# A change to a kernel

A Trainium2 kernel in raw Bass. Each change is traced through the code before it is run; then its result is given, and at the end why.

## The inputs

From the reference program:

~~~python
D_MODEL = 1024
BATCH = 1
SEQ = 128
DEPTH = 2
DEC_BATCH = 1
DEC_SEQ = 256
PAST_LEN = 128
GRID_W = 64
N_EVEN = (DEPTH + 1) // 2
N_ODD = DEPTH // 2
CONV_DIM = 512
CONV_K = 3
POOL_WINDOWS = (2, 4, 8, 16)
N_POOL = 4
POOL_DIM = 512
POOL_GROUP = POOL_DIM // N_POOL
EVEN_IN = 3 * CONV_DIM + POOL_DIM
EVEN_MIX = CONV_DIM + POOL_DIM
N_HEADS = 8
QK_NOPE = 128
QK_ROPE = 64
QK_HEAD = QK_NOPE + QK_ROPE
V_DIM = 128
Q_RANK = 384
KV_RANK = 256
ROPE_THETA = 10000.0
Q_BLOCK = 128
FNET_GROUPS = 4
FNET_GROUP_DIM = 64
FNET_DIM = FNET_GROUPS * FNET_GROUP_DIM
ODD_IN = Q_RANK + KV_RANK + QK_ROPE + FNET_DIM
ODD_MIX = N_HEADS * V_DIM + FNET_DIM
D_FF = 2816
N_EXPERTS = 8
TOP_K = 2
D_FF_EXPERT = 1792
ALPHA = (2 * DEPTH) ** 0.25
BETA = (8 * DEPTH) ** -0.25
LN_EPS = 1e-5
RMS_EPS = 1e-6
kernel_name = "hybrid_diffusion_prefix_trunk_step"
~~~

The reference program's inputs, by name, type and shape:

~~~text
x_prompt: float32 [1, 128, 1024]
x_sample: float32 [1, 256, 1024]
cache_ckv: float32 [1, 1, 128, 256]
cache_kpe: float32 [1, 1, 128, 64]
c: float32 [1, 1024]
c_ctx: float32 [1024]
ada_w: float32 [2, 1024, 6144]
ada_b: float32 [2, 6144]
ln_g: float32 [2, 2, 1024]
ln_b: float32 [2, 2, 1024]
ev_w_in: float32 [1, 1024, 2048]
ev_conv_w: float32 [1, 3, 512]
ev_pool_w: float32 [1, 4, 128, 128]
ev_pool_scale: float32 [1, 512]
ev_w_out: float32 [1, 1024, 1024]
ffn_w_gate: float32 [1, 1024, 2816]
ffn_w_up: float32 [1, 1024, 2816]
ffn_w_down: float32 [1, 2816, 1024]
od_w_in: float32 [1, 1024, 960]
od_q_norm: float32 [1, 384]
od_kv_norm: float32 [1, 256]
od_w_q_b: float32 [1, 384, 1536]
od_w_kv_b: float32 [1, 256, 2048]
od_fnet_w: float32 [1, 256, 256]
od_w_out: float32 [1, 1280, 1024]
moe_router: float32 [1, 1024, 8]
moe_w_gate: float32 [1, 8, 1024, 1792]
moe_w_up: float32 [1, 8, 1024, 1792]
moe_w_down: float32 [1, 8, 1792, 1024]
~~~

## The kernel

This version passes the check below. Parts that the changes do not touch are left out, as marked.

~~~python
from contextlib import ExitStack
import numpy as np
import concourse.bass as bass
from concourse import mybir
F32 = mybir.dt.float32
F32R = mybir.dt.float32r
I32 = mybir.dt.int32
ALU = mybir.AluOpType
ACT = mybir.ActivationFunctionType
AX = mybir.AxisListType
P = 128
D = 1024
KD = D // P
SEQ, DEC, PAST = 128, 256, 128
TOK = SEQ + DEC
NG = TOK // P
DEPTH = 2
# ... lines 18 to 24 left out
QR, KVR = 384, 256
# ... lines 26 to 28 left out
NE = 8
# ... lines 30 to 34 left out
SLOT = 6144
PANEL = SLOT // KD
NPANEL = 6 * D // PANEL
# ... lines 38 to 44 left out
    at, out = 0, {}
# ... lines 46 to 91 left out
        at = 0
# ... lines 93 to 103 left out
        n, at = self.n, self.n % RING
# ... lines 105 to 110 left out
class Ring:
    def __init__(self):
        self.landed, self.used, self.units = [0] * 4, [0] * 4, {}
    def unit(self, name, slot, dmas):
        before = self.used[slot]
        self.landed[slot] += 16 * dmas
        self.used[slot] += 1
        self.units[name] = (slot, self.landed[slot], before)
# ... lines 119 to 125 left out
def plan():
    r = Ring()
    for p in range(NPANEL):
        r.unit(("ada", p), p % 4, 1)
    for t in range(4):
# ... lines 131 to 148 stand in the diff
RING = 6
PIECE = 1024
PAIR_DMAS = 3 + 3 + 2 + 2
def build(nc, x_prompt, x_sample, cache_ckv, cache_kpe, c, c_ctx, ada_w, ada_b, ln_g, ln_b, ev_w_in, ev_conv_w,
          ev_pool_w, ev_pool_scale, ev_w_out, ffn_w_gate, ffn_w_up, ffn_w_down, od_w_in, od_q_norm, od_kv_norm,
          od_w_q_b, od_w_kv_b, od_fnet_w, od_w_out, moe_router, moe_w_gate, moe_w_up, moe_w_down,
          base_rows, odd_rows, dft_rows, pool_inv, y_prompt, y_sample, new_ckv, new_kpe):
    ctx = ExitStack()
    with ctx:
# ... lines 158 to 161 left out
        gate_rows = nc.dram_tensor("gate_rows", (DEPTH, 4, D), F32, kind="Internal").ap()
        WR = sb("ring", [P, 4, SLOT])
# ... lines 164 to 169 left out
        GB = sb("gate_rows", [P, 2, D])
        LG = sb("ln_gain", [P, D])
        LB = sb("ln_bias", [P, D])
        T = sb("temp", [P, D])
        CST = sb("constants", [P, BASE_ROWS.shape[1]])
        MT = sb("mod_cols", [P, DEPTH, 6 * KD, 2])
        ROWS = sb("rows", [NROWS, P])
        BROWS = sb("mod_bias_rows", [DEPTH * 6 * KD, P])
        COLS = sb("cols", [P, NROWS])
# ... lines 179 to 181 left out
        GS = sb("gate_stage", [KD, 4, P])
# ... lines 183 to 186 left out
        PS = ctx.enter_context(nc.psum_tensor("ps", [P, 8, 512], F32))
# ... lines 188 to 190 left out
        ident = cst("ident")
# ... lines 192 to 198 left out
        ZW, UW = SEQ + DEC + 4, SEQ + DEC + 32
        UX, UB, Z, UP, ICNT, SA, SBB, CV, MIX, PW = carve(
            4 * TOK, 4 * TOK, 4 * ZW, 4 * UW, 4 * TOK, UW, UW, ZW, 8 * TOK, 4 * P)
        r4 = lambda a, n: a.rearrange("p (a n) -> p a n", a=n)
        UX, UB, Z, UP, ICNT, MIX, PW = (r4(a, n) for a, n in
# ... lines 204 to 210 left out
        (U, KDUP, CK, QHT, CKT, KPT, OC, FNW, GT, AT) = carve(
            NG * ODD_IN, 4 * P, KVR, 3 * TOK, 2 * 512, 512, ODD_ROWS.shape[1], 2 * FD, 2 * TOK, 4992)
        DC = AT[:, 2304:2304 + DFT_ROWS.shape[1]]
        KVN = AT[:, 3600:3600 + KVR]
        U, KDUP, QHT, CKT, FNW, GT = (r4(a, n) for a, n in ((U, NG), (KDUP, 4), (QHT, 3), (CKT, 2), (FNW, 2), (GT, 2)))
# ... lines 216 to 230 left out
        used = [sem(f"used{s}") for s in range(4)]
# ... lines 232 to 251 left out
        ring, ring_before_ff, pair_base = plan()
# ... lines 253 to 259 left out
        E_FIRST = [pieces.take(2) for _ in range(4)]
        e_n, e_landed = pieces.n, list(pieces.landed)
        E_UNIT_LANDED = [32 if (r - e_n) % RING < 4 else 16 for r in range(RING)]
        def stream_piece(base_n, base_landed, per_unit, unit, c):
            at = (base_n + c) % RING
            return unit * RING + (base_n + c), at, unit * per_unit[at] + (base_landed[at] + per_unit[at])
        ff_piece = lambda unit, c: stream_piece(ff_n, ff_landed, FF_UNIT_LANDED, unit, c)
        e_piece = lambda unit, c: stream_piece(e_n, e_landed, E_UNIT_LANDED, unit, c)
# ... lines 268 to 274 stand in the diff
            return (0, 1) if qt == 0 else (1, 4)
        def slot(name):
            return WR[:, ring.units[name][0], :]
        def wait_unit(eng, name):
            sl, land, _ = ring.units[name]
            eng.wait_ge(landed[sl], land)
        def more_items(eng):
            eng.wait_ge(tab_ready, 1)
            return eng.value_load(TAB[0:1, 0:1], min_val=NE - 1, max_val=TABLE - 4)
# ... lines 284 to 286 left out
        def _(sp):
            def free(name):
                sl, _, before = ring.units[name]
                if before:
                    sp.wait_ge(used[sl], before)
            def panel(dst, src, n, k, name):
                sp.dma_start(dst[:, 0:k * n].rearrange("p (k n) -> p k n", k=k),
                             src.rearrange("(k p) n -> p k n", p=P)).then_inc(landed[ring.units[name][0]], 16)
            def load(name, src):
                free(name)
                rows, n = src.shape
                panel(slot(name), src, n, rows // P, name)
            def raw_free(n, more=0):
                if isinstance(n, int) and n < RING:
                    return
                sp.wait_ge(lo_done, n - (RING - 1) + more)
            def gate_up_piece(piece, gate, up, more=0):
# ... lines 304 to 306 left out
                sp.dma_start(dst[:, :, 0:UCOL], gate).then_inc(raw_in[at], 16)
                sp.dma_start(dst[:, :, UCOL:2 * UCOL], up).then_inc(raw_in[at], 16)
            def down_piece(piece, down, free=False):
# ... lines 310 to 312 left out
                sp.dma_start(RAW[:, at, :], down).then_inc(raw_in[at], 16)
# ... lines 314 to 321 left out
            def moe_gate_up(piece, e, u, c, more=0):
                one, rows, cols = bass.ds(e, 1), slice(2 * c * P, (2 * c + 2) * P), slice(u * UCOL, (u + 1) * UCOL)
                gate_up_piece(piece, moe_w_gate[0, one, rows, cols].rearrange("e (k p) n -> p (e k) n", p=P),
                              moe_w_up[0, one, rows, cols].rearrange("e (k p) n -> p (e k) n", p=P), more)
# ... lines 326 to 328 left out
            def moe_item(i, e, e_next):
                for u in range(UNITS_E):
                    for c in range(4):
                        last = u == UNITS_E - 1
                        moe_gate_up(e_piece(i * UNITS_E + u, c), e_next if last else e, 0 if last else u + 1, c,
# ... lines 334 to 336 left out
            def ada(n):
                l, p = divmod(n, NPANEL)
# ... lines 339 to 345 stand in the diff
                    sp.dma_start(X[:, 1:NG, :], x_sample[0].rearrange("(g p) d -> p g d", p=P)).then_inc(x_in, 16)
            for t in range(4):
# ... lines 348 to 358 stand in the diff
                    for c in range(4):
                        ff_gate_up(ff_piece(i * 2 + b, c), i * 2 + (b + 1), c)
                    ff_down(ff_piece(i * 2 + b, 4), i * 2 + b, 1)
# ... lines 362 to 375 stand in the diff
                sp.wait_ge(used[3], i + pair_base[1][3])
                two = bass.ds(i * 2, 2)
                for k in range(3):
                    sp.dma_start(WR[:, 3, 256 * k:256 * (k + 1)].rearrange("p (h c) -> p h c", h=2),
                                 qb[:, k, two, 0:NOPE]).then_inc(landed[3], 16)
                    sp.dma_start(WR[:, 3, 768 + P * k:768 + P * (k + 1)].rearrange("p (h c) -> p h c", h=2),
                                 qb[:, k, two, NOPE:NOPE + ROPE]).then_inc(landed[3], 16)
                for k in range(2):
                    sp.dma_start(WR[:, 3, 1152 + 256 * k:1408 + 256 * k].rearrange("p (h c) -> p h c", h=2),
# ... lines 385 to 390 stand in the diff
                e = sp.value_load(TAB[0:1, bass.ds(j + 2 + TABLE, 1)], min_val=0, max_val=NE - 1)
                e_next = sp.value_load(TAB[0:1, bass.ds(j + 3 + TABLE, 1)], min_val=0, max_val=NE - 1)
                moe_item(j + 1, e, e_next)
            for g in range(NG):
                sp.wait_ge(x_full, 3 * NG + 1) if g == 0 else sp.wait_ge(x_last, g)
                out = y_prompt[0] if g == 0 else y_sample[0, (g - 1) * P:g * P, :]
                sp.dma_start(out, X[:, g, :]).then_inc(out_done, 16)
            sp.wait_ge(out_done, 16 * NG)
            sp.wait_ge(kv_out, 32)
# ... lines 400 to 414 stand in the diff
            def gain_bias(done):
                pool.wait_ge(lnp_in, 48 * (done + 1))
                for g in range(NG if done < 2 * DEPTH - 1 else 1):
                    pool.wait_ge(ln_x, NG * done + g + 1)
                    if done < 2 * DEPTH - 1:
                        pool.wait_ge(xt_t, 2 * NG * (done + 1) + 2 * g + 2)
                    ch(pool.tensor_tensor(X[:, g, :], X[:, g, :], LG[:, :], ALU.mult))
# ... lines 422 to 428 stand in the diff
            for g, win in enumerate(WINDOWS):
                pool.wait_ge(u_act, g + 1)
                src, width, step, bufs = UP[:, g, :], UW, 1, (SA, SBB)
                while step < win:
                    width -= step
                    dst = bufs[0]
                    ch(pool.tensor_tensor(dst[:, 0:width], src[:, 0:width], src[:, step:step + width], ALU.add))
                    src, bufs, step = dst, (bufs[1], bufs[0]), step * 2
# ... lines 437 to 449 left out
            pool.dma_start(KVN, od_kv_norm[0].partition_broadcast(P)).then_inc(kvn_in, 16)
            pool.dma_start(FNW, od_fnet_w[0].rearrange("(k p) n -> p k n", p=P)).then_inc(fnw_in, 16)
# ... lines 452 to 458 stand in the diff
                g, b = divmod(p, 2)
                if p == 0:
                    pool.wait_ge(odu, 2 * NG)
                last = pool.tensor_copy(KDUP[:, g if g == 0 else g + 1, b * ROPE:(b + 1) * ROPE],
                                        U[:, g, QR + KVR:QR + KVR + ROPE])
            last.then_inc(kd_ready, 1)
            pool.wait_ge(odn, 2)
            pool.dma_start(new_ckv[0, 0], U[:, 0, QR:QR + KVR]).then_inc(kv_out, 16)
            pool.dma_start(new_kpe[0, 0], U[:, 0, QR + KVR:QR + KVR + ROPE]).then_inc(kv_out, 16)
            pool.wait_ge(xt_t, 4 * 2 * NG)
# ... lines 469 to 474 stand in the diff
        def _(act):
            act.dma_start(ROWS[19:27, :], c_ctx.rearrange("(t p) -> t p", p=P)).then_inc(rows_in, 16)
# ... lines 477 to 484 left out
            nc.scalar.activation(SC[:, :, :].rearrange("p k c -> p c k"),
                                 COLS[:, 19:35].rearrange("p (c k) -> p c k", c=2), ACT.Silu).then_inc(sc_ready, 1)
# ... lines 487 to 489 left out
            def sqrt_ln(n):
                for g in range(NG):
# ... lines 492 to 498 stand in the diff
                    act.wait_ge(xt_t, 2 * NG * st + q + 1)
                    for b in range(4):
                        k = half * 4 + b
                        last = nc.scalar.activation(HT[:, k, g * P:(g + 1) * P], PS[:, q, b * P:(b + 1) * P], ACT.Identity,
                                                    scale=MT[:, l, (3 * j + 1) * KD + k, cond:cond + 1],
                                                    bias=MT[:, l, 3 * j * KD + k, cond:cond + 1])
                    last.then_inc(ht_a, 1)
            modulate(0)
# ... lines 507 to 516 left out
            for g in range(NPOOL):
                act.wait_ge(pm_ps, g + 1)
                nc.scalar.activation(MIX[:, 4 + g, :], PS[:, 6 + g % 2, 0:TOK], ACT.Identity,
                                     scale=COLS[:, 12 + g:13 + g]).then_inc(mix_pool, 1)
# ... lines 521 to 532 left out
                nc.scalar.copy(HFS[:, b, 0, :], HF).then_inc(fh_hi, 1)
            act.wait_ge(ht_d, 2)
# ... lines 535 to 541 stand in the diff
            ff_hidden(0, 0)
            ff_hidden(1, 1)
# ... lines 544 to 552 left out
            for q in range(2 * NG):
                h, g = divmod(q, NG)
                act.wait_ge(odi_ps, q + 1)
                nc.scalar.copy(U[:, g, h * 480:(h + 1) * 480], PS[:, q, 0:480]).then_inc(odu, 1)
            act.wait_ge(odu, 2 * NG)
# ... lines 558 to 567 left out
            for q in range(6):
                act.wait_ge(odt_ps, q + 1)
# ... lines 570 to 595 left out
            for q in range(2 * NG):
                g, half = divmod(q, 2)
                act.wait_ge(hkt_ps, q + 1)
                nc.scalar.copy(HK[:, g, half * 512:(half + 1) * 512], PS[:, 1 + q, :]).then_inc(hk, 1)
# ... lines 600 to 607 left out
            def item(i, first):
                for u in range(UNITS_E):
# ... lines 610 to 618 left out
                    act.wait_ge(t_ps, v + 1)
                    nc.scalar.copy(EHS[:, 0, :], PS[:, 1, 0:UCOL]).then_inc(eht_hi, 1)
# ... lines 621 to 629 stand in the diff
                item(j + 1, False)
            y_out(more + 1)
            sqrt_ln(11)
        @block.vector
        def _(dve):
# ... lines 635 to 641 left out
            V.tensor_copy(COLS[:, :], PS[:, 0, 0:NROWS]).then_inc(cols_ready, 1)
            ch(V.tensor_copy(BCOLS[:, :], PS[:, 0, NROWS:NROWS + DEPTH * 6 * KD]))
            for l in range(DEPTH):
                for j in range(2):
# ... lines 646 to 652 stand in the diff
                    at = l * 6 * KD + p * k
                    dve.wait_ge(cols_t, n + 1)
                    V.tensor_tensor(MT[:, l, p * k:(p + 1) * k, :], PS[:, 7, 384:384 + 2 * k].rearrange("p (k c) -> p k c", c=2),
                                    BCOLS[:, at:at + k].unsqueeze(2).broadcast_to([P, k, 2]), ALU.add).then_inc(cols_done, 1)
                for n in group:
                    dve.wait_ge(mm_a, n + 1)
                    if n >= 2:
                        dve.wait_ge(cols_t, n - 1)
                    V.tensor_copy(STG[:, n % 2, 0:384], PS[0:2, 6, 0:384]).then_inc(st_a, 1)
                    if n > group[0]:
# ... lines 663 to 687 stand in the diff
                ch(V.reciprocal(r, r))
                ch(V.tensor_tensor(w, v, r, ALU.mult))
                ch(V.tensor_tensor(w, w, r, ALU.mult))
                ch(V.tensor_scalar(w, w, -0.5, 1.5, ALU.mult, ALU.add))
                ch(V.tensor_tensor(r, r, w, ALU.mult))
            def layer_norm(st, n_sd, y_of):
                dve.wait_ge(lnp_in, 48 * (st + 1))
                def residual(g):
                    x = X[:, g, :]
                    y = y_of(g)
                    if st:
                        dve.wait_ge(x_full, NG * (st - 1) + g + 1)
# ... lines 700 to 704 left out
                    V.tensor_scalar(SM[:, 2 * g:2 * g + 1], SM[:, 29 + 2 * g:30 + 2 * g], LN_EPS, None, ALU.add).then_inc(var_ready, 1)
                def normalise(g):
# ... lines 707 to 711 left out
                    if st == 2 * DEPTH - 1 and g:
                        dve.wait_ge(ln_x, NG * st + g + 1)
                        ch(V.tensor_tensor(x, x, LG[:, :], ALU.mult))
                        V.tensor_tensor(x, x, LB[:, :], ALU.add).then_inc(x_last, 1)
# ... lines 716 to 720 left out
            def y_psum(st):
                def y(g):
                    dve.wait_ge(y_ps, NG * st + g + 1)
                    return PS[:, 2 * g:2 * g + 2, :].rearrange("p a n -> p (a n)")
# ... lines 725 to 739 stand in the diff
                for tok, at, n in SEGZ:
                    last = V.tensor_tensor(Z[:, ct, at:at + n], PS[:, ct, tok:tok + n], UX[:, ct, tok:tok + n], ALU.mult)
                last.then_inc(u_dve, 1)
            dve.wait_ge(u_dve, 4)
            for ct in range(4):
                w = ZW - 2
                tap = lambda k: COLS[:, 4 * k + ct:4 * k + ct + 1]
                if ct:
                    dve.wait_ge(mix_conv, ct)
                ch(V.tensor_scalar(CV[:, 0:w], Z[:, ct, 0:w], tap(0), None, ALU.mult))
                ch(V.scalar_tensor_tensor(CV[:, 0:w], Z[:, ct, 1:1 + w], tap(1), CV[:, 0:w], ALU.mult, ALU.add))
                ch(V.scalar_tensor_tensor(CV[:, 0:w], Z[:, ct, 2:2 + w], tap(2), CV[:, 0:w], ALU.mult, ALU.add))
                for tok, at, n in SEGZ:
# ... lines 753 to 760 stand in the diff
                V.tensor_tensor(WS[:, at, 1, :], RAW[:, at, :], WS[:, at, 0, :].bitcast(F32), ALU.subtract)\
                    .then_inc(lo_done, 1)
            def ff_hidden(f, b):
# ... lines 764 to 767 left out
                V.tensor_tensor(HF, SIL, PS[:, 7, 0:TOK], ALU.mult).then_inc(ff_h, 1)
# ... lines 769 to 777 left out
            with dve.Fori(0, FF_ITERS) as i:
                for b in range(2):
                    for c in range(RING):
                        low(ff_piece(i * 2 + b, c))
                    ff_hidden(i * 4 + (2 + 2 * b), 0)
# ... lines 783 to 790 stand in the diff
            for g in range(NG):
                for b in range(FG):
                    at = 6 * (g * FG + b)
                    ch(V.bn_stats(T[:, at:at + 6], U[:, g, f0 + b * FGD:f0 + (b + 1) * FGD]))
                    ch(V.bn_aggr(T[:, 100 + at:102 + at], T[:, at:at + 6]))
            ch(V.tensor_scalar(SM[:, 64:67], SM[:, 40:43], 1.0 / QR, RMS_EPS, ALU.mult, ALU.add))
            ch(V.tensor_scalar(SM[:, 67:70], SM[:, 43:46], 1.0 / KVR, RMS_EPS, ALU.mult, ALU.add))
            V.tensor_scalar(SM[:, 70:82], T[:, 101:101 + 72:6], LN_EPS, None, ALU.add).then_inc(var_ready, 1)
# ... lines 799 to 802 left out
            last.then_inc(odn, 1)
            dve.wait_ge(kvn_in, 16)
            for g in range(NG):
                last = V.scalar_tensor_tensor(U[:, g, QR:QR + KVR], U[:, g, QR:QR + KVR], SM[:, 85 + g:86 + g], KVN,
                                              ALU.mult, ALU.mult)
            last.then_inc(odn, 1)
            for g in range(NG):
                for b in range(FG):
                    j = g * FG + b
                    part = U[:, g, f0 + b * FGD:f0 + (b + 1) * FGD]
# ... lines 813 to 818 stand in the diff
                V.tensor_tensor(x, T[:, 512:768], T[:, 768:1024], ALU.add).then_inc(signal, 1)
# ... lines 820 to 823 left out
            for q in range(4):
                j, seg = divmod(q, 2)
# ... lines 826 to 836 left out
            with dve.Fori(0, NH // 2) as i:
# ... lines 838 to 845 left out
                for cc in range(NC6 + 3):
                    if cc < NC6:
# ... lines 848 to 851 left out
                        V.tensor_scalar(nm, mx, -SCALE, None, ALU.mult).then_inc(nmax, 1)
                    if 1 <= cc <= NC6:
# ... lines 854 to 858 left out
                        V.tensor_scalar(PB[:, b % 2, 0:n], PB[:, b % 2, 0:n], SM[:, 110 + b % 2:111 + b % 2], None,
                                        ALU.mult).then_inc(p_ready, 1)
                    if cc >= 3:
# ... lines 862 to 864 left out
                        V.tensor_copy(HT[:, bass.ds(i * 2 + h, 1), qt * P:(qt + 1) * P],
# ... lines 866 to 871 stand in the diff
            take = lambda: MS[:, next(cut) + 4:][:, 0:24].rearrange("p (g e) -> p g e", g=NG)
            L, EQ, VI, K1, K2, L2, G, G2, M, PMX = (take() for _ in range(10))
# ... lines 874 to 878 left out
            def best(src, m, k):
                ch(V.tensor_reduce(m, src, AX.X, ALU.max))
# ... lines 881 to 885 left out
            ch(V.scalar_tensor_tensor(L2, K1, -1e30, L, ALU.mult, ALU.add))
            best(L2, m2, K2)
            V.tensor_tensor(M, K1, K2, ALU.add).then_inc(m_ready, 1)
# ... lines 889 to 891 left out
            ch(V.tensor_scalar(w1, MS[:, 3:6], 1.0, None, ALU.add))
            ch(V.reciprocal(w1, w1))
            ch(V.tensor_tensor(w2, MS[:, 3:6], w1, ALU.mult))
# ... lines 895 to 903 stand in the diff
                V.tensor_scalar(posa[:, r].rearrange("p e g -> p g e"), PMX, -1.0 - P * r, None, ALU.add)
                last = V.tensor_copy(ga[:, r].rearrange("p e g -> p g e"), G)
            last.then_inc(pos_ready, 1)
            row = lambda at, n: MS[0:1, at:at + n]
# ... lines 908 to 914 stand in the diff
            ch(V.tensor_scalar(IX, IX, -1.0, None, ALU.add))
            cb = CB.rearrange("o (j c) -> o j c", j=TABLE)
            jc = [1, TABLE, 16]
            ch(V.tensor_scalar(TF[:, 0:1], PF[:, 15:16], float(NE - 1), None, ALU.add))
            for b, name in enumerate(("cand_code", "cand_expert")):
                part = TF[:, 1 + TABLE * b:1 + TABLE * (b + 1)]
                ch(V.tensor_tensor(cb, cand("item").unsqueeze(2).broadcast_to(jc), IX.unsqueeze(1).broadcast_to(jc),
                                   ALU.is_equal))
                ch(V.tensor_tensor(cb, cb, cand(name).unsqueeze(1).broadcast_to(jc), ALU.mult))
# ... lines 924 to 952 left out
            def item(i, first, j=0):
# ... lines 954 to 956 left out
                for u in range(UNITS_E):
                    v = i * UNITS_E + u
                    dve.wait_ge(esil, v + 1)
                    V.tensor_tensor(EH, ESIL, PS[:, 0, UCOL:2 * UCOL], ALU.mult).then_inc(eh, 1)
# ... lines 961 to 991 left out
        def _(pe):
            mm, tr = nc.tensor.matmul, nc.tensor.transpose
            pe.wait_ge(cst_in, 16)
            pe.wait_ge(rows_in, 128)
# ... lines 996 to 1002 stand in the diff
                    for k in range(PANEL // P):
                        last = tr(PS[:, 7, 384 + 2 * k:386 + 2 * k], STG[:, n % 2, k * P:(k + 1) * P], ident[0:2, 0:2])
                        if k == 0:
                            release(last, ("ada", n))
                    last.then_inc(cols_t, 1)
                for n in group:
                    w = slot(("ada", n)).rearrange("p (k n) -> p k n", k=KD)
                    wait_unit(pe, ("ada", n))
                    if n:
                        pe.wait_ge(st_a, n)
                    for h in range(2):
                        if h and n > group[0]:
                            pe.wait_ge(cols_done, n)
                        for k in range(KD):
                            if (h, k) == (0, 4) and n > group[0]:
                                turn(n - 1)
# ... lines 1019 to 1035 stand in the diff
            def x_turned(st, after=None):
                for q in range(2 * NG):
                    g, half = divmod(q, 2)
                    if half == 0:
                        pe.wait_ge(ln_x, NG * (st - 1) + g + 1) if st else pe.wait_ge(x_in, 32)
                    for b in range(4):
                        k = half * 4 + b
                        last = tr(PS[:, q, b * P:(b + 1) * P], X[:, g, k * P:(k + 1) * P], ident)
                        if (q, b) == (0, 0) and after:
                            release(last, after)
                    last.then_inc(xt_t, 1)
            def h_ready(st):
# ... lines 1048 to 1055 stand in the diff
                if t % 4 == 0:
                    wait_unit(pe, ("evin", t // 4))
                if t >= 4:
                    pe.wait_ge(u_act, t - 3)
                for k in range(KD):
                    last = mm(PS[:, t % 4, 0:TOK], w[:, k, (t % 4) * P:(t % 4 + 1) * P], HT[:, k, :],
                              start=(k == 0), stop=(k == KD - 1))
                    if t % 4 == 0 and t and k == 0:
                        release(last, ("evin", t // 4 - 1))
                last.then_inc(u_ps, 1)
                if t == 11:
                    pe.wait_ge(pw_in, 16)
                    for g in range(NPOOL):
# ... lines 1069 to 1071 left out
                        mm(PS[:, 6 + g % 2, 0:TOK], PW[:, g, :], PP[:, g, :], start=True, stop=True).then_inc(pm_ps, 1)
            def project_out(units, per, lhs, ready, after=None):
                n = len(units) * per
                for k in range(n):
# ... lines 1076 to 1079 left out
                    for g in range(NG):
                        for h in range(2):
                            last = mm(PS[:, 2 * g + h, :], lhs(k)[:, g * P:(g + 1) * P], w[:, k % per, h * 512:(h + 1) * 512],
                                      start=(k == 0), stop=(k == n - 1))
                            if (k, g, h) == (0, 0, 0) and after:
                                release(last, after)
                        if k == n - 1:
                            last.then_inc(y_ps, 1)
                    if k % per == per - 1 and k < n - 1:
                        release(last, units[k // per])
            def mix_ready(k):
                if k == 0:
                    pe.wait_ge(u_dve, 4)
                    pe.wait_ge(mix_pool, 4)
# ... lines 1094 to 1101 stand in the diff
                first = mm(out, lh, rh, start=start, stop=False)
                mm(out, lh, rl, start=False, stop=False)
                return first, mm(out, ll, rh, start=False, stop=stop)
            def halves(buf, *at):
                return buf[(slice(None), 0) + at], buf[(slice(None), 1) + at]
# ... lines 1107 to 1126 left out
            def ff_down(f, b, piece, start=False, stop=False, after=False):
                pe.wait_ge(fh_lo, f + 1)
                pe.wait_ge(lo_done, piece[0] + 1)
                for g in range(NG):
                    for h in range(2):
                        left = tuple(HFS[:, b, part, g * P:(g + 1) * P] for part in range(2))
                        first, last = product(PS[:, 2 * g + h, :], left, down_w(piece, h), start, stop)
                        if after and (g, h) == (0, 0):
                            first.then_inc(w_used, 1)
                    if stop:
# ... lines 1137 to 1142 stand in the diff
            with pe.Fori(0, FF_ITERS) as i:
                for b in range(2):
                    f = i * 4 + (2 + 2 * b)
                    unit = [ff_piece(i * 2 + b, c) for c in range(RING)]
                    ff_gate_up(f, 0, unit[0:4])
                    ff_down(f - 1, 1, unit[4])
# ... lines 1149 to 1156 stand in the diff
                w = slot(("odin", h))[:, 0:3840].rearrange("p (k n) -> p k n", k=KD)
                if g == 0:
                    wait_unit(pe, ("odin", h))
                for k in range(KD):
                    last = mm(PS[:, q, 0:480], HT[:, k, g * P:(g + 1) * P], w[:, k, :], start=(k == 0), stop=(k == KD - 1))
# ... lines 1162 to 1186 stand in the diff
            pe.wait_ge(odn, 3)
            dl = dft("latent").rearrange("p (k n) -> p k n", k=2)
            f0 = QR + KVR + ROPE
            for j in range(2):
                cols = slice(f0 + j * P, f0 + (j + 1) * P)
                mm(PS[:, 2 * j, 0:256], U[:, 0, cols], dft("prompt"), start=True, stop=True).then_inc(f1_ps, 1)
                for k in range(2):
                    last = mm(PS[:, 2 * j + 1, :], U[:, 1 + k, cols], dl[:, k, :], start=(k == 0), stop=(k == 1))
# ... lines 1195 to 1212 left out
            with pe.Fori(0, NH // 2) as i:
# ... lines 1214 to 1233 left out
                mm(PS[:, 7, 0:DEC], odc("rot"), QP[:, P:3 * P], start=True, stop=True).then_inc(qrot_ps, 1)
                pe.wait_ge(pj_d, i * 4 + 4)
                pe.wait_ge(qp_ready, i + 1)
                for cc in range(NC6 + 2):
                    if cc < NC6:
# ... lines 1239 to 1244 left out
                        if cc == 0:
                            first.then_inc(used[3], 1)
# ... lines 1247 to 1255 left out
                    if cc >= 2:
# ... lines 1257 to 1262 left out
                        for j in range(hi - lo):
                            last = mm(PS[:, 4 + b % 2, 0:P], VV[:, lo + j, h * P:(h + 1) * P], PTB[:, b % 2, j * P:(j + 1) * P],
                                      start=(j == 0), stop=(j == hi - lo - 1))
                        last.then_inc(o_ps, 1)
            def attn_ready(k):
                if k == 0:
# ... lines 1269 to 1275 stand in the diff
            for g in range(NG):
                for k in range(KD):
                    last = mm(PS[:, 0, g * NE:(g + 1) * NE], HT[:, k, g * P:(g + 1) * P], rw[:, k, :],
                              start=(k == 0), stop=(k == KD - 1))
            last.then_inc(lg_ps, 1)
            for q in range(2 * NG):
                g, half = divmod(q, 2)
# ... lines 1283 to 1296 stand in the diff
                pe.wait_ge(mp_ready, i + 1)
                if not (isinstance(i, int) and i == 0):
                    pe.wait_ge(xe_done, i)
                for k in range(KD):
                    for g in range(NG):
                        last = mm(PS[:, 4 + k // 4, (k % 4) * P:(k % 4 + 1) * P], HK[:, g, k * P:(k + 1) * P], PM[:, g, :],
# ... lines 1303 to 1403 left out
~~~

## The check

Each version is built for the chip and then run in the instruction-level simulator with its race detector on. The run must end, and the outputs must be finite and agree with the reference within bounds. A version can fail by a data race, a semaphore race, a deadlock, NaN or inf, wrong values, a read of memory that it has not written, or a refusal by the build. The simulator fills memory that was never written with NaN and refuses most reads of bytes that still belong to an earlier tile.

## Change 1, to the kernel above

~~~diff
--- before.py
+++ after.py
@@ -131,18 +131,16 @@
         r.unit(("evin", t), t, 1)
     r.unit(("evout", 0), 0, 1)
     r.unit(("evout", 1), 1, 1)
-    for p, s in zip(range(4), (2, 3, 1, 2)):
-        r.unit(("ada", NPANEL + p), s, 1)
+    for n, at in ((8, 2), (9, 3), (10, 1), (11, 2)):
+        r.unit(("ada", n), at, 1)
     before_ff = list(r.used)
-    for p, s in zip(range(4, 8), (1, 2, 3, 1)):
-        r.unit(("ada", NPANEL + p), s, 1)
-    r.unit(("odin", 0), 2, 1)
-    r.unit(("odin", 1), 3, 1)
-    r.unit(("odout", 0), 1, 1)
-    r.unit(("odout", 1), 2, 1)
+    for name, at in ((("ada", 12), 1), (("odin", 0), 2), (("odin", 1), 3), (("ada", 13), 0)):
+        r.unit(name, at, 1)
     pair = (list(r.landed), list(r.used))
     for i in range(NH // 2):
         r.unit(("pair", i), 3, PAIR_DMAS)
+    for name, at in ((("odout", 0), 1), (("odout", 1), 2), (("ada", 15), 3), (("ada", 14), 1)):
+        r.unit(name, at, 1)
     return r, before_ff, pair
 NROWS = 35 + 2 * 4 * KD
 EV_ORDER = (3, 0, 1, 2)
@@ -268,7 +266,9 @@
         ff_used = lambda unit, c: unit * RING + (min(c, 3) + 1 if c < 5 else RING - 1)
         FF_LAST_USED = RING * (UNITS_FF - 1) + 1
         e_used = lambda unit, c: unit * RING + (e_n - RING + c)
-        ADA_GROUPS = (range(0, NPANEL), range(NPANEL, NPANEL + 4), range(NPANEL + 4, 2 * NPANEL))
+        GATES_AT = {7: (0, 1), 11: (2,), 15: (3,)}
+        FOLDS_AT = {7: (1,), 11: (2,), 14: (3,)}
+        MIXER_PANELS = -(-2 * D // PANEL)
         COMBOS = [(h, qt) for h in range(2) for qt in range(NG)]
         NC6 = len(COMBOS)
         def keys(qt):
@@ -339,7 +339,7 @@
                 load(("ada", n), ada_w[l, :, p * PANEL:(p + 1) * PANEL])
             sp.dma_start(CST[:, :], base_rows).then_inc(cst_in, 16)
             sp.wait_ge(rows_in, 128)
-            for n in ADA_GROUPS[0]:
+            for n in range(NPANEL):
                 ada(n)
                 if n == 1:
                     sp.dma_start(X[:, 0, :], x_prompt[0]).then_inc(x_in, 16)
@@ -348,11 +348,13 @@
                 load(("evin", t), ev_w_in[0, :, EV_ORDER[t] * 512:(EV_ORDER[t] + 1) * 512])
             for t in range(2):
                 load(("evout", t), ev_w_out[0, (1 - t) * 512:(2 - t) * 512, :])
-            for n in ADA_GROUPS[1]:
+            for n in (8, 9):
                 ada(n)
             sp.wait_ge(used[0], ring_before_ff[0])
             for c in range(4):
                 ff_gate_up(FF_FIRST[c], 0, c)
+            for n in (10, 11):
+                ada(n)
             ff_down(FF_FIRST[4], 0, 0)
             with sp.Fori(0, FF_ITERS) as i:
                 for b in range(2):
@@ -362,14 +364,10 @@
                     ff_down(ff_piece(i * 2 + b, 5), i * 2 + (b + 1), 0)
             ff_down(FF_LAST, UNITS_FF - 1, 1)
             sp.wait_ge(y_ps, 2 * NG)
-            for n in ADA_GROUPS[2]:
-                ada(n)
+            ada(12)
             for t in range(2):
                 load(("odin", t), od_w_in[0, :, t * 480:(t + 1) * 480])
-            for t in range(2):
-                load(("odout", t), od_w_out[0, t * 640:(t + 1) * 640, :])
-            for c in range(4):
-                moe_gate_up(E_FIRST[c], 0, 0, c)
+            ada(13)
             qb = od_w_q_b[0].rearrange("(k p) (h c) -> p k h c", p=P, h=NH)
             kvb = od_w_kv_b[0].rearrange("(k p) (h c) -> p k h c", p=P, h=NH)
             with sp.Fori(0, NH // 2) as i:
@@ -385,6 +383,13 @@
                                  kvb[:, k, two, 0:NOPE]).then_inc(landed[3], 16)
                     sp.dma_start(WR[:, 3, 1664 + 256 * k:1920 + 256 * k].rearrange("p (h c) -> p h c", h=2),
                                  kvb[:, k, two, NOPE:NOPE + VD]).then_inc(landed[3], 16)
+            for t in range(2):
+                load(("odout", t), od_w_out[0, t * 640:(t + 1) * 640, :])
+            sp.wait_ge(used[0], ring.used[0])
+            for c in range(4):
+                moe_gate_up(E_FIRST[c], 0, 0, c)
+            ada(15)
+            ada(14)
             moe_item(0, 0, 1)
             more = more_items(sp)
             with sp.Fori(0, more) as j:
@@ -400,15 +405,17 @@
         @block.gpsimd
         def _(pool):
             ch = Chain(pool, pool_chain)
-            def store_gates(l):
-                pool.wait_ge(gates_out, l + 1)
-                pool.dma_start(gate_rows[l].rearrange("a (k p) -> k a p", p=P), GS[:, :, :]).then_inc(stored, 16)
+            def store_gate(n):
+                l, j = divmod(n, 2)
+                pool.wait_ge(gates_out, n + 1)
+                pool.dma_start(gate_rows[l, 2 * j:2 * j + 2, :].rearrange("a (k p) -> k a p", p=P),
+                               GS[:, 2 * j:2 * j + 2, :]).then_inc(stored, 16)
             def ln_params(l, j):
                 done = 2 * l + j
                 if done:
                     pool.wait_ge(ln_x, NG * done)
                     pool.wait_ge(x_full, NG * done)
-                pool.wait_ge(stored, 16 * (l + 1))
+                pool.wait_ge(stored, 16 * (done + 1))
                 pool.dma_start(LG[:, :], ln_g[l, j].partition_broadcast(P)).then_inc(lnp_in, 16)
                 pool.dma_start(LB[:, :], ln_b[l, j].partition_broadcast(P)).then_inc(lnp_in, 16)
                 pool.dma_start(GB[:, :, :], gate_rows[l, 2 * j:2 * j + 2, :].partition_broadcast(P)).then_inc(lnp_in, 16)
@@ -422,7 +429,8 @@
                     pool.tensor_tensor(X[:, g, :], X[:, g, :], LB[:, :], ALU.add).then_inc(x_full, 1)
             pool.dma_start(PW, ev_pool_w[0].rearrange("g c d -> c g d")).then_inc(pw_in, 16)
             pool.dma_start(ICNT, pool_inv.partition_broadcast(P)).then_inc(icnt_in, 16)
-            store_gates(0)
+            store_gate(0)
+            store_gate(1)
             ln_params(0, 0)
             pool.wait_ge(icnt_in, 16)
             pool.wait_ge(z_pad, 2)
@@ -452,7 +460,7 @@
             pool.dma_start(CK, cache_ckv[0, 0]).then_inc(cache_in, 16)
             for b in range(2):
                 pool.dma_start(KDUP[:, 1, b * ROPE:(b + 1) * ROPE], cache_kpe[0, 0]).then_inc(cache_in, 16)
-            store_gates(1)
+            store_gate(2)
             gain_bias(1)
             ln_params(1, 0)
             for p in range(2 * NG):
@@ -469,6 +477,7 @@
             pool.dma_start(ROUT.rearrange("p (k e) -> p k e", k=KD),
                            moe_router[0].rearrange("(k p) e -> p k e", p=P)).then_inc(rout_in, 16)
             gain_bias(2)
+            store_gate(3)
             ln_params(1, 1)
             gain_bias(3)
         @block.scalar
@@ -492,7 +501,7 @@
                     sqrt_of(n + g, 2 * g, 1)
             def modulate(st):
                 l, j = divmod(st, 2)
-                act.wait_ge(mt_ready, l + 1)
+                act.wait_ge(mt_ready, st) if st else act.wait_ge(cols_done, MIXER_PANELS)
                 for q in (0, 1, 2, 3, 5):
                     g, half = divmod(q, 2)
                     cond = min(g, 1)
@@ -535,7 +544,8 @@
             act.wait_ge(ht_a, 10)
             for k in range(KD):
                 if k == 0:
-                    act.wait_ge(mm_b, NPANEL + 4)
+                    for at in (1, 2, 3):
+                        act.wait_ge(used[at], ring_before_ff[at])
                 nc.scalar.copy(HX[:, 0, k, :], HT[:, k, :]).then_inc(hx_hi, 1)
             for c in range(5):
                 high(FF_FIRST[c], None)
@@ -621,9 +631,11 @@
                     for c in range(2, RING):
                         high(e_piece(v, c), e_used(v, c))
             more = more_items(act)
-            act.wait_ge(y_ps, 3 * NG)
+            for at in (1, 2):
+                act.wait_ge(used[at], ring.used[at])
             for c in range(4):
                 high(E_FIRST[c], None)
+            act.wait_ge(used[3], ring.used[3])
             dispatched(0)
             item(0, True)
             with act.Fori(0, more) as j:
@@ -646,7 +658,7 @@
                     at = (6 * l + 3 * j + 1) * KD
                     last = V.tensor_scalar(BCOLS[:, at:at + KD], BCOLS[:, at:at + KD], 1.0, None, ALU.add)
             ch(last)
-            def ada(group):
+            def ada(group, between={}):
                 def cols(n):
                     l, p = divmod(n, NPANEL)
                     k = PANEL // P
@@ -663,25 +675,25 @@
                         cols(n - 1)
                     dve.wait_ge(mm_b, n + 1)
                     V.tensor_copy(STG[:, n % 2, 384:768], PS[0:2, 7, 0:384]).then_inc(st_b, 1)
+                    if n in between:
+                        between[n]()
                 cols(group[-1])
-                l, p = divmod(group[-1], NPANEL)
-                if p == NPANEL - 1:
-                    dve.wait_ge(gates_t, l + 1)
-                    V.tensor_copy(GS[:, :, :], PS[0:KD, 6, :].rearrange("k (a p) -> k a p", a=4)).then_inc(gates_out, 1)
+                for n in GATES_AT.get(group[-1], ()):
+                    a = slice(2 * (n % 2), 2 * (n % 2) + 2)
+                    dve.wait_ge(gates_t, n + 1)
+                    if n >= 2:
+                        dve.wait_ge(stored, 16 * (n - 1))
+                    V.tensor_copy(GS[:, a, :], PS[0:KD, 6, 256 * (n % 2):256 * (n % 2) + 256].rearrange("k (a p) -> k a p", a=2))\
+                        .then_inc(gates_out, 1)
+                for st in FOLDS_AT.get(group[-1], ()):
+                    l, j = divmod(st, 2)
                     dve.wait_ge(cols_done, group[-1] + 1)
-                    for j in range(2):
-                        done = 2 * l + j
-                        if done:
-                            lg, lb = (COLS[:, at + (done - 1) * KD:at + done * KD].unsqueeze(2).broadcast_to([P, KD, 2])
-                                      for at in (35, 67))
-                            shift, scale = (MT[:, l, (3 * j + i) * KD:(3 * j + i + 1) * KD, :] for i in range(2))
-                            tmp = T[:, 0:2 * KD].rearrange("p (k c) -> p k c", c=2)
-                            ch(V.tensor_tensor(tmp, scale, lb, ALU.mult))
-                            ch(V.tensor_tensor(shift, shift, tmp, ALU.add))
-                            last = V.tensor_tensor(scale, scale, lg, ALU.mult)
-                            if j == 0:
-                                ch(last)
-                    last.then_inc(mt_ready, 1)
+                    lg, lb = (COLS[:, at + (st - 1) * KD:at + st * KD].unsqueeze(2).broadcast_to([P, KD, 2]) for at in (35, 67))
+                    shift, scale = (MT[:, l, (3 * j + i) * KD:(3 * j + i + 1) * KD, :] for i in range(2))
+                    tmp = T[:, 0:2 * KD].rearrange("p (k c) -> p k c", c=2)
+                    ch(V.tensor_tensor(tmp, scale, lb, ALU.mult))
+                    ch(V.tensor_tensor(shift, shift, tmp, ALU.add))
+                    V.tensor_tensor(scale, scale, lg, ALU.mult).then_inc(mt_ready, 1)
             def rsqrt(n, at, count):
                 v, r, w = SM[:, at:at + count], SM[:, at + count:at + 2 * count], SM[:, 112:112 + count]
                 dve.wait_ge(sd_ready, n)
@@ -725,15 +737,14 @@
                 return y
             def modulate(st):
                 l, j = divmod(st, 2)
-                dve.wait_ge(mt_ready, l + 1)
+                dve.wait_ge(mt_ready, st) if st else dve.wait_ge(cols_done, MIXER_PANELS)
                 dve.wait_ge(xt_t, 2 * NG * st + 5)
                 for k in range(4):
                     last = V.tensor_scalar(HT[:, k, 2 * P:3 * P], PS[:, 4, k * P:(k + 1) * P],
                                            MT[:, l, (3 * j + 1) * KD + k, 1:2], MT[:, l, 3 * j * KD + k, 1:2],
                                            ALU.mult, ALU.add)
                 last.then_inc(ht_d, 1)
-            ada(ADA_GROUPS[0])
-            modulate(0)
+            ada(range(NPANEL), {3: lambda: modulate(0)})
             for ct in range(4):
                 dve.wait_ge(u_ps, 12 + ct + 1)
                 dve.wait_ge(u_act, 12)
@@ -753,8 +764,7 @@
                     last = V.tensor_tensor(MIX[:, ct, tok:tok + n], CV[:, at - 1:at - 1 + n], UB[:, ct, tok:tok + n], ALU.mult)
                 last.then_inc(mix_conv, 1)
             layer_norm(0, 1, y_psum(0))
-            modulate(1)
-            ada(ADA_GROUPS[1])
+            ada(range(8, 12), {8: lambda: modulate(1)})
             def low(piece):
                 n, at, _ = piece
                 dve.wait_ge(hi_done, n + 1)
@@ -783,8 +793,8 @@
                     ff_hidden(i * 4 + (3 + 2 * b), 1)
             low(FF_LAST)
             layer_norm(1, 4, y_psum(1))
-            ada(ADA_GROUPS[2])
             modulate(2)
+            ada([12])
             dve.wait_ge(odu, 2 * NG)
             f0 = QR + KVR + ROPE
             dve.wait_ge(ssq, 1)
@@ -813,6 +823,7 @@
                     last = V.tensor_scalar(part, part, T[:, 100 + 6 * j:101 + 6 * j], SM[:, 88 + j:89 + j],
                                            ALU.subtract, ALU.mult)
             last.then_inc(odn, 1)
+            ada([13])
             def rope(x, ps, signal):
                 ch(V.tensor_tensor(T[:, 512:768], x, odc("cos"), ALU.mult))
                 ch(V.tensor_tensor(T[:, 768:1024], ps, odc("sin"), ALU.mult))
@@ -866,6 +877,7 @@
                                       PS[:, 4 + b % 2:5 + b % 2, 0:P]).then_inc(o_ready, 1)
             ch.n = base + per * (NH // 2)
             layer_norm(2, 8, y_psum(2))
+            ada([14])
             modulate(3)
             b3 = lambda a: a.unsqueeze(2).broadcast_to([P, NG, NE])
             cut = iter(range(8, 900, 24))
@@ -895,9 +907,10 @@
             ch(V.tensor_tensor(G, K1, b3(w1), ALU.mult))
             ch(V.tensor_tensor(G2, K2, b3(w2), ALU.mult))
             ch(V.tensor_tensor(G, G, G2, ALU.add))
+            ada([15])
             dve.wait_ge(m_ready, 1)
             dve.wait_ge(pos_ps, 1)
-            ch(V.scalar_tensor_tensor(PMX, PS[:, 7, 0:24].rearrange("p (g e) -> p g e", g=NG), 1.0, M, ALU.add, ALU.mult))
+            ch(V.scalar_tensor_tensor(PMX, PS[:, 0, 0:24].rearrange("p (g e) -> p g e", g=NG), 1.0, M, ALU.add, ALU.mult))
             posa = POSA.rearrange("p (r e g) -> p r e g", r=3, e=NE)
             ga = GA.rearrange("p (r e g) -> p r e g", r=3, e=NE)
             for r in range(3):
@@ -908,7 +921,7 @@
             EX, PF, IX, CB, TF = row(320, 16), row(336, 16), row(352, 16), row(370, 256), row(640, 33)
             cand = lambda name: cst(name, 1)
             for r in range(2):
-                ch(V.tensor_scalar(EX.rearrange("o (e r) -> o e r", r=2)[:, :, r], PS[0:1, 7, 24:32], float(P * (r + 1)), None,
+                ch(V.tensor_scalar(EX.rearrange("o (e r) -> o e r", r=2)[:, :, r], PS[0:1, 0, 24:32], float(P * (r + 1)), None,
                                    ALU.is_gt))
             ch(V.tensor_tensor_scan(PF, cst("ones", 1)[:, 0:16], EX, 0.0, ALU.mult, ALU.add))
             ch(V.scalar_tensor_tensor(IX, PF, float(NE), EX, ALU.add, ALU.mult))
@@ -996,7 +1009,7 @@
             nb = DEPTH * 6 * KD
             tr(PS[:, 0, NROWS:NROWS + nb], BROWS[:, :], ident[0:nb, 0:nb])
             tr(PS[:, 0, 0:NROWS], ROWS[:, :], ident[0:NROWS, 0:NROWS]).then_inc(rows_t, 1)
-            def ada(group, after=None):
+            def ada(group, after=None, between={}):
                 def turn(n):
                     pe.wait_ge(st_a, n + 1)
                     pe.wait_ge(st_b, n + 1)
@@ -1019,17 +1032,17 @@
                             last = mm(PS[0:2, 6 + h, 0:384], SC[:, k, :], w[:, k, h * 384:(h + 1) * 384],
                                       start=(k == 0), stop=(k == KD - 1))
                             if (n, h, k) == (group[0], 0, 0) and after:
-                                last.then_inc(used[after[0]], 1)
+                                release(last, after)
                         last.then_inc((mm_a, mm_b)[h], 1)
+                    if n in between:
+                        between[n]()
                 turn(group[-1])
                 pe.wait_ge(cols_done, group[-1] + 1)
-                l, p = divmod(group[-1], NPANEL)
-                if p == NPANEL - 1:
-                    pe.wait_ge(st_a, group[-1] + 1)
-                    for j in range(2):
-                        for cond in range(2):
-                            at = (2 * j + cond) * P
-                            last = tr(PS[0:KD, 6, at:at + P], MT[:, l, (3 * j + 2) * KD:(3 * j + 3) * KD, cond], ident)
+                for n in GATES_AT.get(group[-1], ()):
+                    l, j = divmod(n, 2)
+                    for cond in range(2):
+                        at = (2 * j + cond) * P
+                        last = tr(PS[0:KD, 6, at:at + P], MT[:, l, (3 * j + 2) * KD:(3 * j + 3) * KD, cond], ident)
                     last.then_inc(gates_t, 1)
             def release(ins, name):
                 ins.then_inc(used[ring.units[name][0]], 1)
@@ -1048,8 +1061,7 @@
                 pe.wait_ge(ht_a, 5 * (st + 1))
                 pe.wait_ge(ht_d, st + 1)
             pe.wait_ge(sc_ready, 1)
-            ada(ADA_GROUPS[0])
-            x_turned(0)
+            ada(range(NPANEL), between={3: lambda: x_turned(0)})
             h_ready(0)
             for t in range(16):
                 w = slot(("evin", t // 4))[:, 0:4096].rearrange("p (k n) -> p k n", k=KD)
@@ -1094,8 +1106,7 @@
                 if k >= 4:
                     pe.wait_ge(mix_conv, k - 3)
             project_out([("evout", 0), ("evout", 1)], 4, lambda k: MIX[:, (k + 4) % 8, :], mix_ready, ("evin", 3))
-            x_turned(1, ("evout", 1))
-            ada(ADA_GROUPS[1])
+            ada(range(8, 12), ("evout", 1), {8: lambda: x_turned(1)})
             h_ready(1)
             def product(out, left, right, start, stop):
                 (lh, ll), (rh, rl) = left, right
@@ -1137,6 +1148,7 @@
                         last.then_inc(y_ps, 1)
                 if not stop:
                     last.then_inc(w_used, 1)
+            pe.wait_ge(gates_out, 3)
             ff_gate_up(0, 0, FF_FIRST[0:4])
             ff_gate_up(1, 1, FF_FIRST[0:4])
             ff_down(0, 0, FF_FIRST[4], start=True, after=True)
@@ -1149,8 +1161,8 @@
                     ff_gate_up(f + 1, 1, unit[0:4])
                     ff_down(f, 0, unit[5], after=True)
             ff_down(NF - 1, 1, FF_LAST, stop=True)
-            ada(ADA_GROUPS[2])
             x_turned(2)
+            ada([12])
             h_ready(2)
             for q in range(2 * NG):
                 h, g = divmod(q, NG)
@@ -1162,25 +1174,25 @@
                     if (q, k) == (NG, 0):
                         release(last, ("odin", 0))
                 last.then_inc(odi_ps, 1)
-            pe.wait_ge(odu, 2 * NG)
-            pe.wait_ge(odn, 1)
-            for q in range(3):
-                for g in range(NG):
-                    last = tr(PS[:, q, g * P:(g + 1) * P], U[:, g, q * P:(q + 1) * P], ident)
-                    if (q, g) == (0, 0):
-                        release(last, ("odin", 1))
+            def latents_turned():
+                pe.wait_ge(odu, 2 * NG)
+                pe.wait_ge(odn, 1)
+                for q in range(3):
+                    for g in range(NG):
+                        last = tr(PS[:, q, g * P:(g + 1) * P], U[:, g, q * P:(q + 1) * P], ident)
+                    last.then_inc(odt_ps, 1)
+                pe.wait_ge(cache_in, 48)
+                pe.wait_ge(odn, 2)
+                for q in range(2):
+                    for kg in range(4):
+                        src = CK[:, q * P:(q + 1) * P] if kg == 1 else U[:, max(kg - 1, 0), QR + q * P:QR + (q + 1) * P]
+                        last = tr(PS[:, 3 + q, kg * P:(kg + 1) * P], src, ident)
+                    last.then_inc(odt_ps, 1)
+                pe.wait_ge(kd_ready, 1)
+                for kg in range(4):
+                    last = tr(PS[:, 5, kg * P:(kg + 1) * P], KDUP[:, kg, :], ident)
                 last.then_inc(odt_ps, 1)
-            pe.wait_ge(cache_in, 48)
-            pe.wait_ge(odn, 2)
-            for q in range(2):
-                for kg in range(4):
-                    src = CK[:, q * P:(q + 1) * P] if kg == 1 else U[:, max(kg - 1, 0), QR + q * P:QR + (q + 1) * P]
-                    last = tr(PS[:, 3 + q, kg * P:(kg + 1) * P], src, ident)
-                last.then_inc(odt_ps, 1)
-            pe.wait_ge(kd_ready, 1)
-            for kg in range(4):
-                last = tr(PS[:, 5, kg * P:(kg + 1) * P], KDUP[:, kg, :], ident)
-            last.then_inc(odt_ps, 1)
+            ada([13], ("odin", 1), {13: latents_turned})
             pe.wait_ge(oddc_in, 32)
             pe.wait_ge(odt_a, 6)
             mm(PS[:, 6, 0:DEC], odc("rot"), KPT[:, 2 * P:4 * P], start=True, stop=True).then_inc(rot_ps, 1)
@@ -1269,7 +1281,7 @@
                     pe.wait_ge(o_ready, NC6 * NH // 2 + 1)
                     pe.wait_ge(gt, 1)
             project_out([("odout", 0), ("odout", 1)], 5, lambda k: HT[:, k, :] if k < 8 else GT[:, k - 8, :], attn_ready)
-            x_turned(3, ("odout", 1))
+            ada([14], ("odout", 1), {14: lambda: x_turned(3)})
             h_ready(3)
             pe.wait_ge(rout_in, 16)
             rw = ROUT.rearrange("p (k e) -> p k e", k=KD)
@@ -1283,14 +1295,16 @@
                 for b in range(4):
                     last = tr(PS[:, 1 + q, b * P:(b + 1) * P], HT[:, half * 4 + b, g * P:(g + 1) * P], ident)
                 last.then_inc(hkt_ps, 1)
+            pe.wait_ge(hk, 2 * NG)
+            ada([15])
             pe.wait_ge(m_ready, 1)
             mask = MS[:, 8 + 4 + 8 * 24:8 + 4 + 9 * 24].rearrange("p (g e) -> p g e", g=NG)
             for g in range(NG + 1):
                 for b in range(min(g + 1, NG)):
                     m = cst("before") if b == g else cst("ones")
-                    last = mm(PS[:, 7, g * NE:(g + 1) * NE], m, mask[:, b, :], start=(b == 0), stop=(b == min(g, NG - 1)))
+                    last = mm(PS[:, 0, g * NE:(g + 1) * NE], m, mask[:, b, :], start=(b == 0), stop=(b == min(g, NG - 1)))
             last.then_inc(pos_ps, 1)
-            pe.wait_ge(hk, 2 * NG)
+            pe.wait_ge(gates_out, 4)
             pe.wait_ge(pos_ready, 1)
             more = more_items(pe)
             def dispatch(i):
~~~

### Trace

1. The diff, hunk by hunk.
 - plan(): ada panels 13-15 get new slots. odout moves after the pairs.
 - GATES_AT, FOLDS_AT and MIXER_PANELS replace ADA_GROUPS.
 - SP: load order; ada 13 in slot 0; E_FIRST after the pairs; then ada 15 and ada 14.
 - Pool: `store_gates(l)` becomes `store_gate(n)`, one DMA per norm (gates_out, stored, GS, gate_rows).
 - ACT: modulate waits mt_ready st or cols_done 3; new waits on used[1..3].
 - DVE: ada gets `between`; gate copies, folds and ada calls move; positions are read from bank 0.
 - PE: ada gets `between`; gate transposes per norm in bank 6; latents turned inside ada([13]); new waits on gates_out 3 and 4.

2. Panel arithmetic. PANEL = 6144/8 = 768, so NPANEL is 8 and a panel gives 6 of the 48 columns per layer. Norm j needs shift and scale in columns 24j to 24j+15. MIXER_PANELS = ceil(2048/768) = 3, giving 18 columns, which covers 16. Fold 1 at panel 7, fold 2 at panel 11 and fold 3 at panel 14 (layer columns up to 41; 24-39 needed) all have their columns. Gate columns 16-23 and 40-47 are complete at panels 3, 7, 11 and 15. On DVE, modulate(0) runs after the n=3 copies, when cols(2) has run, so cols_done reaches 3.

3. Ring counts. Before the FFN, used is 4 for slot 0 (ada 0, ada 4, evin 0, evout 0), 5 for slot 1 (ada 1, ada 5, evin 1, evout 1, ada 10), 5 for slot 2 and 4 for slot 3. Can the loads of ada 10 and 11 lock up? ada 10 needs evout 1, released by the first matmul of ada 8. ada 11 needs ada 8, released in turn(8) during n=9. SP has only the unblocked raw pieces and the used[0] wait in front of them. No cycle.

4. After the FFN, ada 12, odin 0, odin 1 and ada 13 take slots 1, 2, 3 and 0. used does not count the FFN's use of the ring, but SP stands behind `sp.wait_ge(y_ps, 2 * NG)`. That is set by the closing matmuls, which the Trainium skill's tensor page says complete in program order, and every low and high piece precedes them. Later `sp.wait_ge(used[0], ring.used[0])` holds E_FIRST until ada 13 is released. ada 15 waits for the four pair releases in slot 3, and ada 14 for odout 0. PE consumes 14 before 15, and both loads depend only on earlier PE work, so the swapped load order is harmless.

5. Does PE wait in a circle at ada([13])? Matmuls 13 need st_a 13, given by DVE in ada([12]). latents_turned needs odn and kd_ready, which DVE and Pool give without panel 13. turn(13) then needs st_a and st_b 14, which DVE gives after its odn work. The same shape holds for ada([14]): layer_norm(2) gives ln_x before DVE reaches the panel copies.

6. PSUM. Gate rows 0 and 1 sit in bank 6 after panel 7, and h_ready(0) no longer follows the GS copy, because modulate(0) is now earlier. The next bank 6 write is the pool matmul at t=11. It reads PP, and Pool reaches its windows only after store_gate(1), which waited for gates_out 2; the exact PP wait is in lines left out. Gate 2 is covered by `pe.wait_ge(gates_out, 3)` before the FFN, and gate 3 by gates_out 4. Positions in bank 0 follow m_ready, and `more_items(pe)` waits for tab_ready after the EX reads. hk transposes use banks 1-6, and ada([15]) stands behind hk 6.

7. x_turned(0) now overwrites bank 0 between panels 3 and 4. The COLS and BCOLS copies from bank 0 precede DVE's st_a increments, and PE has waited for st_a 3 at n=3. Closed.

8. The gate stores. Pool now issues
 `store_gate(0)`
 `store_gate(1)`
 `ln_params(0, 0)`.
 Each store waits gates_out n+1 and ends in `.then_inc(stored, 16)`. DVE makes both gate copies back to back after panel 7 (`7: (0, 1)`), with no stored wait for n=0 or 1. Nothing between the two stores on Pool waits for the first to land, so both are in flight on one semaphore.

9. Then ln_params(0,0) does `pool.wait_ge(stored, 16 * (done + 1))`, that is stored >= 16, while 32 increments are outstanding. Can 16 mean anything other than store 0 landed? The skill's DMA page says the engines of a DMA finish independently, and that when two DMAs in flight share one semaphore such a wait can pass before the earlier one has landed, filled by the later one's increments. Store 0 could give 9 and store 1 could give 7. That page also says two DMAs through one queue are not ordered in their writes. The next line loads GB from `gate_rows[0, 0:2]`, store 0's destination.

10. Is there any other order between store 0 and that read? The only semaphore on the stores is stored. gates_out says GS is written, not sent. The removed code issued one store per layer and waited 16*(l+1), with layer 1's store issued much later, after the earlier total had been waited for. So the ambiguity is new: the wait can be met by a mix of both stores' increments.

11. A second wait for 16: DVE, before gate 2 overwrites GS[:, 0:2], does `dve.wait_ge(stored, 16 * (n - 1))` = 16. It has reached there through lnp_in, whose loads Pool issues on the same queue behind both stores. Pool's later waits, 32 for ln_params(0,1), 48 and 64, equal the full totals issued at their time and are unambiguous.

12. Ranking. Slots, banks, folds and panel order hold on the printed lines, and no deadlock or unwritten read appears. The wait for 16 on stored with two stores outstanding exists on every schedule and is met early, before the first layer norm. Wrong gates would be the consequence, but the detector should meet the semaphore itself first. A report of the dependent DRAM access as a data race is the nearer alternative. Forecast: a semaphore race on stored.

Verdict before the run: it fails with a semaphore race (chance of passing: 8 in 100).

### Result

The version failed with a data race.

~~~text
PsumBankConflict: PSUM bank conflict (core 0): DVE READ(ps) and the earlier PE WRITE(ps) both use PSUM bank 6, partitions 0-31, and nothing orders them: the earlier instruction is PE instruction #206 and engine DVE is only synchronized with PE instructions through #204.
Prior Instruction I-4014 :  PE Matmult out=[dt.float32@ps_set+3456:[[4096, 8], [1, 128]]] in=[dt.float32@sb_constants_set:[[601, 128], [1, 128]], dt.float32@sb_mod_cols_set+81:[[192, 128], [2, 8]]] start_tensor_calc=True stop_tensor_calc=True is_transpose=True tile_size=(128, 32) tile_position=(0, 0)  update:S[gates_t]++1
Current Instruction I-2124 : DVE TensorCopy wait:S[gates_t]>=1 out=[dt.float32@sb_gate_stage_set:[[512, 8], [1, 256]]] in=[dt.float32@ps_set+3072:[[4096, 8], [1, 256]]]  update:S[gates_out]++1
Prior Instruction Traceback:
  File
~~~

## Trying a fix

PE #206 is the prior instruction. Its output, ps+3456, is bank 6, column 384, and its input is mod column 40, condition 1: gate 1's last transpose. The DVE copy of gate 0 waits only for gates_t>=1, which covers PE through #204. `7: (0, 1)` made PE fill both halves of bank 6 in a row, while the copy became two, the first released halfway. Disjoint columns do not separate accesses to one bank. The copy has to wait for the group's last gate; groups 11 and 15 have one gate each and keep their counts. Waiting on DVE suffices, since PE can finish both gates unaided. Steps 8 to 10 show a further fault: two stores in flight on `stored` before a wait for 16. Issuing store 1 after `ln_params(0, 0)` orders its increments behind that wait.

~~~diff
--- before.py
+++ after.py
@@ -431,6 +431,6 @@
             pool.dma_start(ICNT, pool_inv.partition_broadcast(P)).then_inc(icnt_in, 16)
             store_gate(0)
+            ln_params(0, 0)
             store_gate(1)
-            ln_params(0, 0)
             pool.wait_ge(icnt_in, 16)
             pool.wait_ge(z_pad, 2)
@@ -681,5 +681,5 @@
                 for n in GATES_AT.get(group[-1], ()):
                     a = slice(2 * (n % 2), 2 * (n % 2) + 2)
-                    dve.wait_ge(gates_t, n + 1)
+                    dve.wait_ge(gates_t, GATES_AT[group[-1]][-1] + 1)
                     if n >= 2:
                         dve.wait_ge(stored, 16 * (n - 1))
~~~

Both DVE gate copies now follow every transpose of their group, and store 1 follows the wait for store 0, so 16 on `stored` has one meaning for Pool and DVE. No count changes and no cycle appears: PE needs no gate copy between the two gates. The remaining risk is the pool matmul into bank 6 at t=11, likely ordered through Pool in left-out lines, and later panel moves that the first fault kept from running. Chance of passing: 77 in 100.

The patched version passed the check.

The pass confirms both edits together; no run tests the reordered stores alone, and the patched version was not run on a chip. The patch cures the conflict: gate 0's copy no longer overlaps gate 1's transposes. Store 1 is now issued only after store 0 has landed. A PE wait on gates_out between the two gates would also serve. That Pool orders the t=11 matmul is a guess at left-out lines.

## Why change 1 failed

The deciding rule is in the Trainium skill's PSUM page: two engines that access one bank and quadrant at the same time collide whatever the columns, and colliding reads mostly get wrong data. Before the change, DVE copied all the gates of a layer once, after one increment on PE's final transpose. On a chip the values could go wrong only where the two accesses overlap in time; no chip run is shown.

For stored, an increment that a wait does not count is safe when it is ordered after the wait, or after the increments counted.

The trace in hindsight. Step 6 missed the conflict. From "Gate rows 0 and 1 sit in bank 6 after panel 7", a true sentence, it looked only for the next later writer of the bank. It never ran the pair of loops against each other. The printed lines sufficed: `last.then_inc(gates_t, 1)` inside PE's loop, no wait before its second trip, and DVE's `dve.wait_ge(gates_t, n + 1)`.

Steps 8 to 10 found a different fault, and the rule for waits above and the DMA page support it; no run shows a report of it. One detail in step 9 is false: the line after the wait loads LG, and the GB load is the third line after it, but nothing between them waits for store 0. Step 12 ranked it first, though the bank conflict comes earlier: it is at gate 0's copy, before any store is issued. Step 12's "banks ... hold" is false.

In the patched version store 1 is issued after Pool's wait for 16, so DVE's wait for 16 also means that store 0 has landed.

To carry over. When one producer step and its semaphore are split into several that share a PSUM bank, run both engines' loops together: unless something else orders the two, a consumer released by the first increment can read the bank while the second write goes on, and within one quadrant disjoint columns do not help.
